# A change to a kernel

A Trainium2 kernel in raw Bass. Each change is traced through the code before it is run; then its result is given, and at the end why.

## The inputs

From the reference program:

~~~python
D_MODEL = 1024
BATCH = 1
SEQ = 128
DEPTH = 2
DEC_BATCH = 1
DEC_SEQ = 512
PAST_LEN = 128
GRID_W = 64
Q_BLOCK = 128
ROPE_THETA = 10000.0
DIFF_HEADS = 4
DIFF_HEAD_DIM = 64
DIFF_V_DIM = 2 * DIFF_HEAD_DIM
DIFF_QK_WIDTH = DIFF_HEADS * 2 * DIFF_HEAD_DIM
DIFF_WIDTH = DIFF_HEADS * DIFF_V_DIM
GQA_HEADS = 8
GQA_KV_HEADS = 2
GQA_HEAD_DIM = 64
GQA_GROUP = GQA_HEADS // GQA_KV_HEADS
GQA_WIDTH = GQA_HEADS * GQA_HEAD_DIM
GQA_KV_WIDTH = GQA_KV_HEADS * GQA_HEAD_DIM
FOURIER_GROUPS = 4
FOURIER_GROUP_DIM = 128
FOURIER_WIDTH = FOURIER_GROUPS * FOURIER_GROUP_DIM
N_BRANCH = 3
BRANCH_WIDTH = 512
IN_SIZES = (DIFF_QK_WIDTH, DIFF_QK_WIDTH, DIFF_WIDTH, GQA_WIDTH, GQA_KV_WIDTH, GQA_KV_WIDTH,
            FOURIER_WIDTH, N_BRANCH * D_MODEL)
IN_COLS = sum(IN_SIZES)
PEER_HEADS = 8
PEER_KEYS = 128
PEER_EXPERTS = PEER_KEYS * PEER_KEYS
PEER_QUERY_DIM = 128
PEER_HALF = PEER_QUERY_DIM // 2
PEER_TOPK = 16
PEER_CHUNK = 128
DEEPNORM_ALPHA = (2 * DEPTH) ** 0.25
def setup_inputs(seed: int = 0) -> dict:
    key = jax.random.key(seed)
    ks = jax.random.split(key, 24)
    def nrm(k, shape, scale):
        return jax.random.normal(k, shape, jnp.float32) * scale
    d = D_MODEL
    return {
        'x_prompt': nrm(ks[0], (BATCH, SEQ, d), 1.0),
        'x_sample': nrm(ks[1], (DEC_BATCH, DEC_SEQ, d), 1.0),
        'cache_diff_k': nrm(ks[2], (DEC_BATCH, DEPTH, PAST_LEN, DIFF_HEADS, 2 * DIFF_HEAD_DIM), 1.0),
        'cache_diff_v': nrm(ks[3], (DEC_BATCH, DEPTH, PAST_LEN, DIFF_HEADS, DIFF_V_DIM), 1.0),
        'cache_gqa_k': nrm(ks[4], (DEC_BATCH, DEPTH, PAST_LEN, GQA_KV_HEADS, GQA_HEAD_DIM), 1.0),
        'cache_gqa_v': nrm(ks[5], (DEC_BATCH, DEPTH, PAST_LEN, GQA_KV_HEADS, GQA_HEAD_DIM), 1.0),
        'c': nrm(ks[6], (DEC_BATCH, d), 1.0),
        'c_ctx': nrm(ks[7], (d,), 1.0),
        'w_mod': nrm(ks[8], (DEPTH, d, 6 * d), 0.5 * d ** -0.5),
        'b_mod': nrm(ks[9], (DEPTH, 6 * d), 0.01),
        'w_in': nrm(ks[10], (DEPTH, d, IN_COLS), d ** -0.5),
        'diff_lam': nrm(ks[11], (DEPTH, 4, DIFF_HEAD_DIM), 0.1),
        'diff_norm_g': 1.0 + nrm(ks[12], (DEPTH, DIFF_V_DIM), 0.01),
        'q_norm_g': 1.0 + nrm(ks[13], (DEPTH, GQA_HEAD_DIM), 0.01),
        'k_norm_g': 1.0 + nrm(ks[14], (DEPTH, GQA_HEAD_DIM), 0.01),
        'w_branch': nrm(ks[15], (DEPTH, N_BRANCH, BRANCH_WIDTH, d), DEEPNORM_BETA * BRANCH_WIDTH ** -0.5),
        'w_out': nrm(ks[16], (DEPTH, d, d), DEEPNORM_BETA * d ** -0.5),
        'ln_g': 1.0 + nrm(ks[17], (DEPTH, 2, d), 0.01),
        'ln_b': nrm(ks[18], (DEPTH, 2, d), 0.01),
        'peer_wq': nrm(ks[19], (DEPTH, d, PEER_HEADS * PEER_QUERY_DIM), d ** -0.5),
        'peer_subkeys': nrm(ks[20], (DEPTH, PEER_HEADS, 2, PEER_KEYS, PEER_HALF), PEER_HALF ** -0.5),
        'peer_u': nrm(ks[21], (DEPTH, PEER_EXPERTS, d), d ** -0.5),
        'peer_v': nrm(ks[22], (DEPTH, PEER_EXPERTS, d), DEEPNORM_BETA),
    }
def setup_inputs(seed=0):
    import zlib
    import numpy as np
    out = dict(_drawn_inputs(seed))
    spreads = {}
    factors = {'cache_diff_k': 7.599,
     'cache_diff_v': 7.265,
     'cache_gqa_k': 8.0,
     'cache_gqa_v': 8.0,
     'b_mod': 3.993,
     'diff_lam': 8.0,
     'diff_norm_g': 8.0,
     'q_norm_g': 8.0,
     'k_norm_g': 5.68}
    for name, (base, spread) in spreads.items():
        noise = np.random.default_rng([zlib.crc32(name.encode()), seed]).standard_normal(out[name].shape)
        drawn = base * np.exp(spread * noise) if base else spread * noise
        out[name] = __import__('jax').numpy.asarray(drawn.astype(out[name].dtype))
    for name, factor in factors.items():
        out[name] = (out[name] * factor).astype(out[name].dtype)
    return out
~~~

## The kernel

This version passes the check below. Parts that the changes do not touch are left out, as marked.

~~~python
from contextlib import ExitStack
from dataclasses import dataclass
import concourse.bass as bass
from concourse import mybir
from concourse.alu_op_type import AluOpType as ALU
F32 = mybir.dt.float32
F32R = mybir.dt.float32r
U32 = mybir.dt.uint32
BF16 = mybir.dt.bfloat16
ACT = mybir.ActivationFunctionType
AX = mybir.AxisListType
P = 128
D = 1024
KC = D // P
LAYERS = 2
NT = 5
T = NT * P
TILES = ((0, 1, 2), (3, 4))
# ... lines 19 to 119 left out
    pm: object
def group_of(t):
    return 0 if t in TILES[0] else 1
def out_step(group, k):
    return (0, 4 * len(TILES[0]))[group] + len(TILES[group]) * k
def layer_at(l, per_layer, n):
    return l * per_layer + n
def trunk(nc, weights, u_rows, v_rows, consts, match_in, x_in, cond, bcol, rows, lnrows, cache_k, cache_v, x_wait,
          y, new_dk, new_dv, new_gk, new_gv, gate_matrix, gate_splits, code_rows):
    ctx = ExitStack()
    with ctx:
        def sem(name):
            return ctx.enter_context(nc.semaphore(name))
        slab_floats = 53200
        slab_at = -(-nc.sbuf_base // 32) * 32
        ctx.enter_context(nc.sbuf_tensor("slab", [P, slab_floats], F32))
        def at(name, shape, offset, dt=F32):
            size = 1
            for s in shape:
                size *= s
            size = size // 2 if dt == BF16 else size
            assert offset + size <= slab_floats, (name, offset, size)
            t = nc.alloc_sbuf_tensor_at(name, [P] + list(shape), dt, offset=slab_at + 4 * offset)
            return t, offset + -(-size // 8) * 8
        o = 0
        const, o = at("const", [NCONST], o)
        row_at = o
        row, o = at("row", [512], o)
        sidx, _ = at("sidx", [NS, P], row_at, U32)
        sgate, _ = at("sgate", [NS, P], row_at + NS * P)
        bc, o = at("bc", [48], o)
        modc, o = at("modc", [48, 2], o)
        cnd, o = at("cnd", [KC, 2], o)
        cnds, o = at("cnds", [KC, 32], o)
        stats, o = at("stats", [NT, 2, 6], o)
        mv, o = at("mv", [NT, 2], o)
# ... lines 156 to 161 stand in the diff
        rinv, o = at("rinv", [4, 2], o)
        rneg, o = at("rneg", [2], o)
        steps_at = o
        steps, _ = at("steps", [TOPK, TOPK], steps_at, BF16)
        o = steps_at + TOPK * TOPK // 2
        masks, o = at("masks", [7], o, U32)
        ring_at = o
        ring, o = at("ring", [RING, SLOT], o)
        ht_at = o
        hT, o = at("hT", [KC, T], o)
        x_at = o
        x, o = at("x", [NT, D], o)
        gate2, o = at("gate2", [2, D], o)
        arena = o
        ring_lo, _ = at("ring_lo", [RING, SLOT], ring_at, F32R)
        hT_lo, _ = at("hT_lo", [KC, T], ht_at, F32R)
        h_hi = [at("h_hi_a", [KC, COLS[0]], x_at, F32R)[0], at("h_hi_b", [KC, COLS[1]], x_at + KC * COLS[0], F32R)[0]]
        def of_group(name, chunks, offset, dt=F32):
            a, t = at(name + "_a", [chunks, COLS[0]], offset, dt)
            b, t = at(name + "_b", [chunks, COLS[1]], t, dt)
            return [a, b], t
        def of_tile(pair, t):
            g = group_of(t)
            return pair[g][:, :, (t - FIRST[g]) * P:(t - FIRST[g]) * P + P]
        z_at = o
        z, o = at("z", [2, NT, 512], o)
        zk, o = at("zk", [NT, P], o)
        q_at = o
        qT, o = of_group("qT", 8, o)
        k_at = o
        kT, o = at("kT", [5, 768], o)
        V, o = at("V", [6, 640], o)
        f_at = o
        fT, o = of_group("fT", 4, o)
        ck_at = o
        ckb, _ = at("ckb", [640], ck_at)
# ... lines 198 to 200 left out
        xn, _ = at("xn", [NT, D], z_at)
# ... lines 202 to 326 left out
        ropes = const[:, C_ROPES:C_ROPES + P].rearrange("p (t f) -> p t f", t=4)
        PS = ctx.enter_context(nc.psum_tensor("PS", [P, 8 * 512], F32))
        def bank(b, a=0, e=512):
            return PS[:, b * 512 + a:b * 512 + e]
        def ln_bank(part, t, h):
            return 4 + (2 * t + h) % 4 if part == 0 else (6, 4, 2, 0, 2)[t] + h
        def query_at(j, size):
            if j < 4:
                return 6 + j // 2, 2 * size * (j % 2)
            return (2 + j % 2 if j < 8 else j % 4), 0
        def merge_banks(group, j):
            n = COLS[group]
            if group == 0:
                return bank(2 * (j % 2), 0, n), bank(2 * (j % 2) + 1, 0, n)
            b = j if j < 4 else j % 2
            return bank(b, 0, n), bank(b, n, 2 * n)
        slot_full = [sem(f"slot_full{i}") for i in range(RING + 1)]
        setup = sem("setup")
        ring_free = sem("ring_free")
        layer_free = sem("layer_free")
        bc_in = sem("bc_in")
        params = sem("params")
        ln1_rows = sem("ln1_rows")
        ln2_rows = sem("ln2_rows")
        kv_stored = sem("kv_stored")
        cond_clear = sem("cond_clear")
        cond_in = sem("cond_in")
        cond_ready = sem("cond_ready")
        mod_full = sem("mod_full")
        mrow_ready = sem("mrow_ready")
        col_full = sem("col_full")
        mod_ready = sem("mod_ready")
        modc_ready = sem("modc_ready")
        diag_ready = sem("diag_ready")
        row_full = sem("row_full")
        row_ready = sem("row_ready")
# ... lines 363 to 368 stand in the diff
        z_full = sem("z_full")
        z_ready = sem("z_ready")
        blk_ready = sem("blk_ready")
        tr_full = sem("tr_full")
        tr_ready = sem("tr_ready")
        f1_full = sem("f1_full")
        f1_ready = sem("f1_ready")
        f2_full = sem("f2_full")
        f2_ready = sem("f2_ready")
        f2_edges = sem("f2_edges")
        lam_sum = sem("lam_sum")
        lam_exp = sem("lam_exp")
        s_full = sem("s_full")
        tail_full = sem("tail_full")
        mx_ready = sem("mx_ready")
        p_ready = sem("p_ready")
        w_ready = sem("w_ready")
        t_full = sem("t_full")
        fifth_ready = sem("fifth_ready")
        pT_ready = sem("pT_ready")
        o_full = sem("o_full")
        o_ready = sem("o_ready")
# ... lines 391 to 397 stand in the diff
        in_hi_ready = sem("in_hi_ready")
        in_lo_ready = sem("in_lo_ready")
        mhi_ready = sem("mhi_ready")
        mhi_full = [sem(f"mhi_full{i}") for i in range(2)]
        hi_stored = [sem(f"hi_stored{i}") for i in range(2)]
        lo_stored = [sem(f"lo_stored{i}") for i in range(2)]
        mlo_ready = sem("mlo_ready")
        olo_ready = sem("olo_ready")
        keys_full = sem("keys_full")
        mT_hi_ready = sem("mT_hi_ready")
        mT_lo_ready = sem("mT_lo_ready")
        mg_full = sem("mg_full")
        sg_ready = sem("sg_ready")
        mg_done = sem("mg_done")
        out_full = sem("out_full")
        out_done = sem("out_done")
        q_full = sem("q_full")
        q_ready = sem("q_ready")
        sc_full = sem("sc_full")
        score_ready = sem("score_ready")
        best_ready = sem("best_ready")
        sif_ready = sem("sif_ready")
        sif16_ready = sem("sif16_ready")
        exp_ready = sem("exp_ready")
        code_ready = sem("code_ready")
        code_away = sem("code_away")
        code_full = [sem(f"code_full{i}") for i in range(2)]
        match_full = sem("match_full")
        matched_a = sem("matched_a")
        matched_b = sem("matched_b")
        table_full = sem("table_full")
        quad_full = sem("quad_full")
        quad_ready = sem("quad_ready")
        g_stored = [sem(f"g_stored{i}") for i in range(2)]
        g_early = sem("g_early")
        g_front = sem("g_front")
# ... lines 434 to 583 left out
                load_g(1, 1)
                store_gates(NB // 2, NB, g_stored[1])
                sp.wait_ge(h_full, layer_at(l, 2 * NB, 2))
                load(l, PEER + RING)
                with sp.Fori(0, NB // 2 - 2) as i:
                    for u in range(4):
                        b2 = u // 2
                        if u % 2 == 0:
                            sp.wait_ge(h_full, l * (2 * NB) + i * 4 + 2 * (b2 + 2))
                        else:
                            sp.wait_ge(v_full, l * NB + i * 2 + (b2 + 1))
                        sp.dma_start(ring[:, (RING + 1 + u) % RING, :],
                                     weights[bass.ds(l * PER_LAYER + i * 4 + (PEER + RING + 1 + u), 1)]
                                     .rearrange("o p f -> (o p) f")
                                     ).then_inc(slot_full[(RING + 1 + u) % RING], 16)
                        if u % 2 == 0:
                            if u == 0:
                                sp.wait_ge(g_stored[1], layer_at(l, 16 * ND, 16 * ND))
                            sp.wait_ge(weighed, l * NB + i * 2 + (b2 + 1))
                            load_g(i * 2 + (2 + b2), b2)
                for s in range(2 * NB - 3, 2 * NB):
                    old = s - RING
                    if old % 2:
                        sp.wait_ge(h_full, layer_at(l, 2 * NB, 2 * ((old + 1) // 2 + 1)))
                    else:
                        sp.wait_ge(v_full, layer_at(l, NB, old // 2))
                    load(l, PEER + s)
                    if s < 2 * NB - 1:
                        b = s - (2 * NB - 3) + NB - 2
                        sp.wait_ge(weighed, layer_at(l, NB, b - 1))
                        load_g(b, b % 2)
            for t in range(NT):
                sp.wait_ge(layer_done, t + 1)
                sp.dma_start(y[t], x[:, t, :]).then_inc(y_stored, 16)
            sp.wait_ge(y_stored, 16 * NT)
        @block.gpsimd
# ... lines 620 to 626 stand in the diff
                    return ap[l:l + 1]
                pool.dma_start(bc[:, :], one(bcol).rearrange("o p n -> (o p) n")).then_inc(bc_in, 16)
                if l:
                    pool.wait_ge(got_used, N_GATHER * l)
                pool.dma_start(row[:, :], one(rows).rearrange("o n -> (o n)").partition_broadcast(P)).then_inc(params, 16)
                pool.dma_start(ckb[:, :], one(cache_k).rearrange("o p n -> (o p) n")).then_inc(params, 16)
# ... lines 633 to 639 stand in the diff
                    nc.gpsimd.tensor_tensor(ring_lo[:, p, :], ring[:, p, :], in_hi[k % 2][:, :].bitcast(F32),
                                            ALU.subtract).then_inc(in_lo_ready, 1)
                pool.wait_ge(blk_ready, layer_at(l, N_BLK, 2))
                pool.dma_start(one(new_gk).rearrange("o p n -> (o p) n"), zk[:, 0, :]).then_inc(kv_stored, 16)
                pool.wait_ge(z_ready, layer_at(l, N_Z, 5 * 9))
                pool.dma_start(one(new_dk).rearrange("o p n -> (o p) n"), z[:, 0, 0, :]).then_inc(kv_stored, 16)
                pool.dma_start(one(new_dv).rearrange("o p n -> (o p) n"), V[:, 0, 0:512]).then_inc(kv_stored, 16)
                pool.dma_start(one(new_gv).rearrange("o p n -> (o p) n"), V[:, 0, 512:640]).then_inc(kv_stored, 16)
                def slot_lo(g):
                    n = split_slot(0, g)
                    pool.wait_ge(mhi_ready, layer_at(l, N_MHI, g + 1))
                    nc.gpsimd.tensor_tensor(slot_lo_at(n), slot_at(n), mhi[g % 2][:, :].bitcast(F32),
                                            ALU.subtract).then_inc(mlo_ready, 1)
                for g in range(10):
                    slot_lo(g)
                pool.wait_ge(row_full, layer_at(l, 2, 2))
                pool.dma_start(lnr[:, :, :], lnrows[l * 2:l * 2 + 1].rearrange("o a n -> (o a n)")
                               .partition_broadcast(P)).then_inc(ln1_rows, 16)
                for g in range(10, 12):
                    slot_lo(g)
                for group in range(2):
                    pool.wait_ge(mg_full, layer_at(l, N_MG, 24 * group + 24))
                    for t in TILES[group]:
                        pool.dma_start(x_mix[:, t, :], x_wait[l, t] if l else x_in[t]).then_inc(x_back[t], 16)
                pool.wait_ge(out_full, layer_at(l, N_OUT, N_OUT))
                pool.dma_start(match[:, :, :].rearrange("p a k -> p (a k)").bitcast(F32), match_in).then_inc(table_full, 16)
                for t in range(NS + 1, NT):
                    pool.wait_ge(sif_ready, layer_at(l, NT, t + 1))
                    nc.gpsimd.tensor_copy(sif16[:, :, :, :], sif[:, :, :].unsqueeze(3).broadcast_to([P, 16, TOPK, TOPK])
                                          ).then_inc(sif16_ready, 1)
                pool.wait_ge(g_stored[0], layer_at(l, 16 * ND, 16 * ND))
                def gather(phase, k):
                    n = phase * P + k
                    if n == GB // 2:
                        pool.wait_ge(g_stored[1], layer_at(l, 16 * ND, 16 * ND - 16))
                        pool.wait_ge(g_early, 16 * (l + 1))
                        pool.wait_ge(g_front, 16 * (l + 1))
                    if n >= GB:
                        pool.wait_ge(got_used, layer_at(l, N_GATHER, n - GB + 1))
                    pool.indirect_dma_start(
                        out=got[n % GB], out_offset=None,
                        in_=u_rows[:, :] if phase % 2 == 0 else v_rows[:, :],
                        in_offset=bass.IndirectOffsetOnAxis(ap=sidx[:, phase // 2, k:k + 1], axis=0),
                    ).then_inc(got_full[n % GB], 16)
                for phase in range(PHASES):
                    if phase % 2 == 0:
                        pool.wait_ge(sidx_ready, layer_at(l, NS, phase // 2 + 1))
                    for k in range(P):
                        gather(phase, k)
                pool.wait_ge(v_full, layer_at(l, NB, NB))
                pool.dma_start(lnr2[:, :, :], lnrows[l * 2 + 1:l * 2 + 2].rearrange("o a n -> (o a n)")
                               .partition_broadcast(P)).then_inc(ln2_rows, 16)
            pool.wait_ge(kv_stored, 64 * LAYERS)
        @block.tensor
        def _(pe):
            mm = nc.tensor.matmul
            def group(out, pairs):
                for n, (a, b) in enumerate(pairs):
                    last = mm(out, a, b, start=(n == 0), stop=(n == len(pairs) - 1))
                return last
            def turn(out, in_):
                return nc.tensor.transpose(out, in_, ident)
            def mod_product(slot_w, out):
                w = slot_w.rearrange("p (k n) -> p k n", k=KC)
                for c in range(KC):
                    g = c % 4
# ... lines 706 to 712 stand in the diff
                    mm(out, a_hi, b_lo, start=False, stop=False)
                    return mm(out, a_lo, b_hi, start=False, stop=final)
                def modulation(slot, out):
                    wait_slot(pe, l, slot)
                    mod_product(slot_at(slot), out)
                def mod_columns(n, rows, b):
                    pe.wait_ge(mrow_ready, n)
                    for k in range(8):
                        last = turn(bank(b + k // 4, k % 4 * P, k % 4 * P + P), rows[:, k * P:k * P + P])
                    last.then_inc(col_full, 1)
                for k in range(FIRST_MODS):
# ... lines 724 to 729 stand in the diff
                    for t in tiles:
                        pe.wait_ge(xn_ready, layer_at(l, 10, 5 * part + t + 1))
                        for h in range(2):
                            j = 10 * part + 2 * t + h
                            if part == 0 and t >= 2:
                                if h == 0:
                                    pe.wait_ge(hT_ready, layer_at(l, N_HT, t - 1))
                                else:
                                    pe.wait_ge(hT_vector, layer_at(l, N_HTV, t - 1))
                            for c in range(4):
                                last = turn(bank(ln_bank(part, t, h), c * P, c * P + P),
                                            src[:, t - first, (4 * h + c) * P:(4 * h + c + 1) * P])
                            last.then_inc(xT_full, 1)
                ln_turn(0, xn, range(3))
                def modulations(k):
                    if k in COLUMNS_AFTER:
                        mod_columns(layer_at(l, N_COL, COLUMNS_AFTER[k] + 1), mrow, 6)
                    for n in range(16):
                        if IN_SLOT[k] < MOD2_SLOT[n] <= IN_SLOT[k] + MODS_AFTER[k]:
                            if n % 4 == 0 and n:
                                pe.wait_ge(modc_ready, layer_at(l, 4, n // 4))
                            modulation(MOD2_SLOT[n], bank(6 + n % 4 // 2, 256 * (n % 2), 256 * (n % 2) + 256))
                def project(k, turns=()):
                    pe.wait_ge(in_lo_ready, layer_at(l, N_IN, k + 1))
                    w_hi = in_hi[k % 2][:, :].rearrange("p (k n) -> p k n", k=KC)
                    w_lo = ring_lo[:, POSITION[IN_SLOT[k]], :].rearrange("p (k n) -> p k n", k=KC)
                    for t in range(NT):
                        j = 5 * k + t
                        if k == 0:
                            pe.wait_ge(h_lo_ready, layer_at(l, NT, t + 1))
                        if j >= 4:
                            pe.wait_ge(z_ready, layer_at(l, N_Z, j - 3))
                        for c in range(KC):
                            last = three(bank(j % 4, 0, 256), of_tile(h_hi, t)[:, c, :], hT_lo[:, c, t * P:t * P + P],
                                         w_hi[:, c, :], w_lo[:, c, :], c == 0, c == KC - 1)
                        last.then_inc(z_full, 1)
                        if k == 0 and t < 2:
                            ln_turn(0, xn, [t + 3])
# ... lines 768 to 953 left out
                def project_out(grp):
                    pe.wait_ge(mg_done, layer_at(l, N_MG, 24 * grp + 23))
                    tiles = TILES[grp]
# ... lines 957 to 1149 left out
        def _(act):
            A = nc.scalar.activation
            act.wait_ge(cond_in, 16)
            act.wait_ge(cond_clear, 1)
            A(cnds[:, :, 0:2], cnd[:, :, :], ACT.Silu).then_inc(cond_ready, 1)
            def mod_rows(slots, n, dst, src):
                act.wait_ge(mod_full, slots)
                if n is not None:
                    act.wait_ge(col_full, n)
                nc.scalar.copy(dst, src).then_inc(mrow_ready, 1)
            with act.Fori(0, LAYERS) as l:
                def root(k, n, n0=0):
                    act.wait_ge(var_ready, layer_at(l, N_STD, k + 1))
                    A(std[:, n0:n], var[:, n0:n], ACT.Sqrt).then_inc(std_ready, 1)
                def modulate(part, tiles):
                    for t in tiles:
                        s = 0 if t == 0 else 1
                        for h in range(1 if part == 0 else 2):
                            j = 10 * part + 2 * t + h
                            act.wait_ge(xT_full, layer_at(l, N_XT, j + 1))
                            b = ln_bank(part, t, h)
                            for c in range(4):
                                k = 4 * h + c
                                q = 24 * part + k
                                last = A(hT[:, k, t * P:t * P + P], bank(b, c * P, c * P + P), ACT.Identity,
                                         bias=modc[:, q, s:s + 1], scale=modc[:, q + 8, s:s + 1])
                            last.then_inc(hT_ready, 1)
                def in_slot_hi(k):
                    if k < N_IN:
                        wait_slot(act, l, IN_SLOT[k])
                        nc.scalar.copy(in_hi[k % 2][:, :], ring[:, POSITION[IN_SLOT[k]], :]).then_inc(in_hi_ready, 1)
                act.wait_ge(acc_taken, l + 1)
                for n in range(2):
                    mod_rows(layer_at(l, N_MOD, 4 * n + 4), None, mrow_first[n][:, :], PS[:, 1024 * n:1024 * n + 1024])
                root(0, NT)
                in_slot_hi(0)
                act.wait_ge(mod_ready, layer_at(l, 2, 1))
                for t in range(NT):
# ... lines 1188 to 1197 stand in the diff
                A(lamw[:, 2:4], lamw[:, 0:2], ACT.Exp).then_inc(lam_exp, 1)
                def project(k, turns=()):
                    for t in range(NT):
                        for args in turns[t] if turns else ():
                            qk_out(*args)
                        j = 5 * k + t
                        act.wait_ge(z_full, layer_at(l, N_Z, j + 1))
                        src = bank(j % 4, 0, 256)
                        if k < 2:
                            dst = z[:, 0, t, :].rearrange("p (c v d) -> p c v d", c=4, v=2)[:, :, k, :]
                            last = nc.scalar.copy(dst, src.rearrange("p (c d) -> p c d", c=4))
                        elif k == 2:
                            nc.scalar.copy(zk[:, t, :], src[:, 0:P])
                            last = nc.scalar.copy(V[:, t, 512:640], src[:, P:256])
                        else:
                            n = (k - 3) // 2
                            cols = slice(256 * ((k - 3) % 2), 256 * ((k - 3) % 2) + 256)
                            dst = [z[:, 1, t, cols], z[:, 0, t, cols], V[:, t, cols], z[:, 1, t, cols]][n]
                            last = nc.scalar.copy(dst, src)
                        last.then_inc(z_ready, 1)
                    in_slot_hi(k + 2)
                    for n, after in ((2, 1), (3, 4), (4, 7), (5, 9)):
                        if k == after:
                            mod_rows(layer_at(l, N_MOD, 4 * n + 4), layer_at(l, N_COL, n), mrow[:, :], PS[:, 3072:4096])
                tr = [0]
                def qk_out(dst, n, scale=1.0):
                    j = tr[0]
                    act.wait_ge(tr_full, layer_at(l, N_TR, j + 1))
                    src = bank(4 + j % 2, 0, n * P)
                    if dst.ndim == 3:
                        src = src.rearrange("p (c n) -> p c n", c=n)
                    if scale == 1.0:
                        nc.scalar.copy(dst, src).then_inc(tr_ready, 1)
                    else:
                        nc.scalar.mul(dst, src, scale).then_inc(tr_ready, 1)
                    tr[0] += 1
# ... lines 1234 to 1276 left out
                def exps(g):
# ... lines 1278 to 1281 left out
                    for m in range(2):
                        last = A(prob[:, g % 2, m, 0:w], PS[:, s0 + m * 640:s0 + m * 640 + w], ACT.Exp,
                                 bias=nbias[:, g % 2, m:m + 1], scale=-1.0, accum_out=rsum[:, g % 2, m:m + 1])
# ... lines 1285 to 1320 left out
                def sigmoids(group, j):
# ... lines 1322 to 1324 left out
                    A(sg[:, j % 2, 0:COLS[group]], merge_banks(group, j)[1], ACT.Sigmoid).then_inc(sg_ready, 1)
# ... lines 1326 to 1345 left out
                def exp_best(t, b):
                    act.wait_ge(best_ready, l * NT + t + 1)
                    A(b.pw[:, :, :], b.pv[:, :, :], ACT.Exp).then_inc(exp_ready, 1)
                slot_hi(0, 1)
                for j in range(24):
                    if j == 8:
                        for t in range(NT):
                            act.wait_ge(br_full, layer_at(l, N_BR, t + 1))
                            for g in range(2):
                                if t in TILES[g]:
# ... lines 1356 to 1366 left out
                for t in TILES[0]:
                    root(3 + t, t + 1, t)
                for t in TILES[0]:
# ... lines 1370 to 1417 left out
                def one_hot(t, n, side):
# ... lines 1419 to 1423 left out
                    A(h[:, side, :, :].rearrange("p k n -> p (k n)"), bank(4 + side), ACT.Relu
# ... lines 1425 to 1457 left out
                def gelu(b, buf_wait=True):
                    for j in range(2):
# ... lines 1460 to 1462 left out
                        A(act_g[:, j, :], bank(j, 0, TD), ACT.Gelu).then_inc(gelu_ready, 1)
# ... lines 1464 to 1468 left out
                def picked_gelu(s):
                    act.wait_ge(picked_ready, layer_at(l, NS, s + 1))
                    A(weight[:, :], picked[:, :], ACT.Gelu).then_inc(picked_act, 1)
                def block_of(i, u):
                    b = i * 2 + u
                    gelu(b)
                    split_hi((3 + 2 * u) % RING, i + (3 + 2 * u) // RING)
                    weight_hi(b, u)
                    split_hi((4 + 2 * u) % RING, i + (4 + 2 * u) // RING)
                act.wait_ge(g_stored[0], layer_at(l, 16 * ND, 16 * ND))
                split_hi(2, 0)
                gelu(0, False)
                split_hi(3, 0)
                weight_hi(0, 0)
                split_hi(0, 1)
                block_of(0, 1)
                for phase in range(PHASES):
                    first, final = phase * TURNS, phase * TURNS + TURNS
                    with act.Fori(max(first, 1), min(final, NB // 2 - 1)) as i:
                        for u in range(2):
                            block_of(i, u)
                    if phase % 2 == 0:
                        picked_gelu(phase // 2)
                gelu(NB - 2)
                split_hi(3, NB // 2 - 1)
                weight_hi(NB - 2, 0)
                gelu(NB - 1)
                weight_hi(NB - 1, 1)
                root(13, NT)
        @block.vector
        def _(dve):
            tt, ts_, copy = nc.vector.tensor_tensor, nc.vector.tensor_scalar, nc.vector.tensor_copy
            stt = nc.vector.scalar_tensor_tensor
            reduce = nc.vector.tensor_reduce
            nc.vector.memset(cnds[:, :, :], 0.0).then_inc(cond_clear, 1)
            for _ in range(2):
                nc.vector.memset(lamw[:, 10:11], 0.0).then_inc(ring_free, 1)
                dve.drain()
            nc.vector.memset(lamw[:, 10:11], 0.0).then_inc(acc_taken, 1)
            dve.wait_ge(setup, 16)
# ... lines 1509 to 1515 stand in the diff
                def statistics(src, tiles=range(NT), all_of=None):
                    for t in tiles:
                        for h in range(2):
                            nc.vector.bn_stats(stats[:, t, h, :], src[:, t, 512 * h:512 * h + 512])
                    aggregate(tiles if all_of is None else all_of)
                def aggregate(tiles=range(NT)):
                    a, e = tiles[0], tiles[-1] + 1
                    dve.drain()
                    for t in tiles:
                        nc.vector.bn_aggr(mv[:, t, :], stats[:, t, :, :].rearrange("p a b -> p (a b)"))
                    dve.drain()
                    ts_(var[:, a:e], mv[:, a:e, 1], EPS, None, ALU.add).then_inc(var_ready, 1)
                def inverse_root(k, tiles=range(NT)):
                    a, e = tiles[0], tiles[-1] + 1
                    root_wait(k)
                    nc.vector.reciprocal(rstd[:, a:e], std[:, a:e])
                    dve.drain()
                def h_low(t):
                    ts = slice(t * P, t * P + P)
                    dve.wait_ge(h_hi_ready, layer_at(l, NT, t + 1))
                    tt(hT_lo[:, :, ts], hT[:, :, ts], of_tile(h_hi, t).bitcast(F32), ALU.subtract).then_inc(h_lo_ready, 1)
                def normalise(t, dst):
                    return ts_(dst, x[:, t, :], mv[:, t, 0:1], rstd[:, t:t + 1], ALU.subtract, ALU.mult)
                def post_norm(src, rows_sb, tiles, done=None):
                    for t in tiles:
                        stt(x[:, t, :], src[:, t, :], mv[:, t, 0:1], rows_sb[:, 0, :], ALU.subtract, ALU.mult)
                    dve.drain()
                    for t in tiles:
                        last = stt(x[:, t, :], x[:, t, :], rstd[:, t:t + 1], rows_sb[:, 1, :], ALU.mult, ALU.add)
                        if done is not None:
                            last.then_inc(done, 1)
                def mod_add(n):
                    dve.wait_ge(col_full, layer_at(l, N_COL, n + 1))
                    at_bank = 2 * n if n < 2 else 6
                    parts = PS[:, 512 * at_bank:512 * at_bank + 1024].rearrange("p (q g r) -> p q r g", q=8, g=4)[:, :, 0:2, :]
                    cols, more = modc[:, 8 * n:8 * n + 8, :], bc[:, 8 * n:8 * n + 8].unsqueeze(2).broadcast_to([P, 8, 2])
                    reduce(cols, parts, AX.X, ALU.add)
                    dve.drain()
                    if n == 1:
                        stt(cols, cols, 1.0, more, ALU.add, ALU.add).then_inc(mod_ready, 1)
                    else:
                        last = tt(cols, cols, more, ALU.add)
                        if n:
# ... lines 1559 to 1569 stand in the diff
                    for c in range(4):
                        k = 4 + c
                        s = 0 if t == 0 else 1
                        last = ts_(hT[:, k, t * P:t * P + P], bank(4 + (2 * t + 1) % 4, c * P, c * P + P),
                                   modc[:, k + 8, s:s + 1], modc[:, k, s:s + 1], ALU.mult, ALU.add)
                    last.then_inc(hT_vector, 1)
                    dve.drain()
                    if t:
                        h_low(t - 1)
                h_low(NT - 1)
                dve.wait_ge(params, layer_at(l, 16 * PARAM_DMAS, 16 * PARAM_DMAS))
                lv = row[:, 0:256].rearrange("p (a b d) -> p a b d", a=2, b=2)
                tt(lamp[:, :, :], lv[:, :, 0, :], lv[:, :, 1, :], ALU.mult)
                dve.drain()
                reduce(lamw[:, 0:2], lamp[:, :, :], AX.X, ALU.add).then_inc(lam_sum, 1)
                dve.wait_ge(lam_exp, l + 1)
                tt(lamw[:, 4:5], lamw[:, 2:3], lamw[:, 3:4], ALU.subtract)
                copy(lamw[:, 6:7], const[:, bass.ds(l * 2 + (C_LAM + 1), 1)])
                dve.drain()
                tt(lamw[:, 4:5], lamw[:, 4:5], const[:, bass.ds(l * 2 + C_LAM, 1)], ALU.add)
                dve.drain()
                ts_(lamw[:, 5:6], lamw[:, 4:5], -1.0, None, ALU.mult)
                def rotary(v, heads):
                    e = v.rearrange("p t h (f two) -> p t h f two", two=2)
                    xe, xo = e[:, :, :, :, 0], e[:, :, :, :, 1]
                    c = ropec.unsqueeze(2).broadcast_to([P, 4, heads, 32])
                    s = ropes.unsqueeze(2).broadcast_to([P, 4, heads, 32])
                    r = [rot[:, n, 0:4 * heads * 32].rearrange("p (t h f) -> p t h f", t=4, h=heads) for n in range(4)]
                    tt(r[0], xe, c, ALU.mult)
                    tt(r[1], xo, s, ALU.mult)
                    tt(r[2], xe, s, ALU.mult)
                    tt(r[3], xo, c, ALU.mult)
                    dve.drain()
                    tt(xe, r[0], r[1], ALU.subtract)
                    return tt(xo, r[2], r[3], ALU.add)
                gq = z[:, 0, :, :].rearrange("p t (h d) -> p (t h) d", d=64)
# ... lines 1606 to 1616 left out
                nc.vector.reciprocal(rstd[:, 0:50], std[:, 0:50])
                dve.drain()
                for v, n0, n, g0 in ((gq, 0, 40, 256), (gk, 40, 10, 320)):
                    tt(v, v, rstd[:, n0:n0 + n].unsqueeze(2).broadcast_to([P, n, 64]), ALU.mult)
# ... lines 1621 to 1652 left out
                def weights_of(g):
# ... lines 1654 to 1663 left out
                    stt(rneg[:, b:b + 1], rinv[:, q, 1:2], lamw[:, 5:6], rsum[:, 0, 0:1], ALU.mult, ALU.mult)
# ... lines 1665 to 1667 left out
                    stt(wd[:, b, 0:w], prob[:, 0, 1, 0:w], rneg[:, b:b + 1], prob[:, 0, 0, 0:w],
# ... lines 1669 to 1722 left out
                def mixed_in(group, j):
                    tiles = TILES[group]
# ... lines 1725 to 1732 left out
                    stt(x_mix[:, t, cols], x_mix[:, t, cols], ALPHA, otmp[:, j % 2, :], ALU.mult, ALU.add).then_inc(out_done, 1)
# ... lines 1734 to 1755 left out
                nc.vector.reciprocal(rstd[:, 0:20], std[:, 0:20])
                dve.drain()
                ts_(rstd[:, 0:20], rstd[:, 0:20], lamw[:, 6:7], None, ALU.mult)
                dve.drain()
                gated(0, 2)
                tt(dv4, dv4, rstd[:, 0:20].rearrange("p (t h) -> p t h", t=NT).unsqueeze(3).broadcast_to([P, NT, 4, P]),
# ... lines 1762 to 1779 left out
                for t in TILES[0]:
                    renormed(t, 3 + t)
                    aggregate([t])
                for t in TILES[0]:
                    inverse_root(6 + t, [t])
                    normalise(t, xn2[:, t, :]).then_inc(xn_ready, 1)
# ... lines 1786 to 1838 left out
                def places(b):
# ... lines 1840 to 1850 left out
                    stt(r, g, -16.0, flat, ALU.mult, ALU.add)
# ... lines 1852 to 1974 left out
                normalise(3, xn2[:, 0, :]).then_inc(xn_ready, 1)
# ... lines 1976 to 1978 left out
                normalise(4, xn2[:, 1, :]).then_inc(xn_ready, 1)
# ... lines 1980 to 2003 left out
                def rows_of(phase, turn, c):
# ... lines 2005 to 2009 left out
                    if phase % 2 == 0:
                        hs = hT[:, :, s * P:s * P + P]
                        stt(b3, b3, 1.0, hs, ALU.mult, ALU.mult,
                            accum_out=pick16[:, c:c + 1]).then_inc(got_used, 1)
                    else:
                        stt(sums[c % 4], b3, weight16[:, c:c + 1], sums[c % 4], ALU.mult, ALU.add).then_inc(got_used, 1)
# ... lines 2016 to 2039 left out
                def mix_row(t):
# ... lines 2041 to 2047 left out
                    stt(x[:, t, :], x[:, t, :], ALPHA, acc[:, 0, :], ALU.mult, ALU.add)
# ... lines 2049 to 2086 left out
                for t in range(ND):
                    stt(x[:, NS + t, :], x[:, NS + t, :], ALPHA, mixed[:, t, :], ALU.mult, ALU.add)
# ... lines 2089 to 2168 left out
def build(nc):
    def dram(name, shape, kind):
        return nc.dram_tensor(name, shape, F32, kind=kind).ap()
    ins = {n: dram(n, s, "ExternalInput") for n, s in (
        ("weights", (LAYERS * PER_LAYER, P, SLOT)), ("u_rows", (LAYERS * EXPERTS, D)),
        ("v_rows", (LAYERS * EXPERTS, D)), ("consts", (P, NCONST)), ("match_in", (P, 512)), ("x_in", (NT, P, D)),
# ... lines 2175 to 2180 left out
    x_wait = dram("x_wait", (LAYERS, NT, P, D), "Internal")
    gate_splits = dram("gate_splits", (2 * N_SPLITS, P, SLOT), "Internal")
    code_rows = dram("code_rows", (P // 4, P, P // 2), "Internal")
    trunk(nc, **ins, **outs, gate_matrix=gate_matrix, x_wait=x_wait, gate_splits=gate_splits, code_rows=code_rows)
def layouts(np, i):
# ... lines 2186 to 2189 left out
    return {
# ... lines 2191 to 2196 left out
        "x_in": np.concatenate([i["x_prompt"].reshape(1, P, D), i["x_sample"].reshape(4, P, D)], 0),
# ... lines 2198 to 2218 left out
~~~

## The check

Each version is built for the chip and then run in the instruction-level simulator with its race detector on. The run must end, and the outputs must be finite and agree with the reference within bounds. A version can fail by a data race, a semaphore race, a deadlock, NaN or inf, wrong values, a read of memory that it has not written, or a refusal by the build. The simulator fills memory that was never written with NaN and refuses most reads of bytes that still belong to an earlier tile.

## Change 1, to the kernel above

~~~diff
--- before.py
+++ after.py
@@ -156,6 +156,7 @@
         var, o = at("var", [64], o)
         std, o = at("std", [64], o)
         rstd, o = at("rstd", [64], o)
+        shift, o = at("shift", [NT], o)
         lamw, o = at("lamw", [16], o)
         nbias, o = at("nbias", [2, 2], o)
         rsum, o = at("rsum", [2, 2], o)
@@ -363,6 +364,7 @@
         var_ready = sem("var_ready")
         std_ready = sem("std_ready")
         xn_ready = sem("xn_ready")
+        shift_ready = sem("shift_ready")
         xT_full = sem("xT_full")
         hT_ready = sem("hT_ready")
         hT_vector = sem("hT_vector")
@@ -391,7 +393,7 @@
         dn_ready = sem("dn_ready")
         br_full = sem("br_full")
         br_ready = sem("br_ready")
-        x_away = sem("x_away")
+        x_away = [sem(f"x_away{g}") for g in range(2)]
         x_back = [sem(f"x_back{t}") for t in range(NT)]
         h_hi_ready = sem("h_hi_ready")
         h_lo_ready = sem("h_lo_ready")
@@ -620,7 +622,7 @@
         def _(pool):
             pool.dma_start(cnd[:, :, :], cond.rearrange("p (k s) -> p k s", s=2)).then_inc(cond_in, 16)
             for t in range(NT):
-                pool.dma_start(x[:, t, :], x_in[t]).then_inc(x_away, 16)
+                pool.dma_start(x[:, t, :], x_in[t]).then_inc(x_away[group_of(t)], 16)
             pool.dma_start(const[:, :], consts).then_inc(setup, 16)
             for l in range(LAYERS):
                 def one(ap):
@@ -633,7 +635,7 @@
                 pool.dma_start(V[:, 5, :], one(cache_v).rearrange("o p n -> (o p) n")).then_inc(params, 16)
                 for t in range(NT if l else 0):
                     pool.wait_ge(layer_free, NT * (l - 1) + t + 1)
-                    pool.dma_start(x_wait[l, t], x[:, t, :]).then_inc(x_away, 16)
+                    pool.dma_start(x_wait[l, t], x[:, t, :]).then_inc(x_away[group_of(t)], 16)
                 for k in range(N_IN):
                     p = POSITION[IN_SLOT[k]]
                     pool.wait_ge(in_hi_ready, layer_at(l, N_IN, k + 1))
@@ -706,7 +708,6 @@
                     last = mm(out[32 * g:32 * g + 32, :], cnds[:, c, :], w[:, c, :], start=(c < 4), stop=(c >= 4))
                 last.then_inc(mod_full, 1)
             pe.wait_ge(cond_ready, 1)
-            pe.wait_ge(setup, 16)
             with pe.Fori(0, LAYERS) as l:
                 def three(out, a_hi, a_lo, b_hi, b_lo, first, final):
                     mm(out, a_hi, b_hi, start=first, stop=False)
@@ -724,6 +725,8 @@
                     if k == 4:
                         pe.wait_ge(acc_taken, l + 1)
                     modulation(k, PS[:, 256 * k:256 * k + 256])
+                    if k == 5:
+                        pe.wait_ge(setup, 16)
                     if k in (5, 7):
                         mod_columns(layer_at(l, N_COL, k // 7 + 1), mrow_first[k // 7], 2 * (k // 7))
                 def ln_turn(part, src, tiles, first=0):
@@ -1188,10 +1191,17 @@
                     modulate(0, [t])
                     act.drain()
                     if t == 0:
-                        act.wait_ge(x_away, layer_at(l, 16 * NT, 16 * NT))
-                        act.wait_ge(xn_ready, layer_at(l, 10, NT))
+                        act.wait_ge(x_away[0], layer_at(l, 16 * len(TILES[0]), 16 * len(TILES[0])))
+                        act.wait_ge(xn_ready, layer_at(l, 10, 3))
+                    if t == 3:
+                        act.wait_ge(x_away[1], layer_at(l, 16 * len(TILES[1]), 16 * len(TILES[1])))
                     act.wait_ge(hT_vector, layer_at(l, N_HTV, t + 1))
                     nc.scalar.copy(of_tile(h_hi, t), hT[:, :, t * P:t * P + P]).then_inc(h_hi_ready, 1)
+                    if t == 0:
+                        act.wait_ge(shift_ready, l + 1)
+                    if t < 2:
+                        A(xn[:, t + 3, :], x[:, t + 3, :], ACT.Identity, bias=shift[:, t + 3:t + 4],
+                          scale=rstd[:, t + 3:t + 4]).then_inc(xn_ready, 1)
                     if t == 2:
                         in_slot_hi(1)
                 act.wait_ge(lam_sum, l + 1)
@@ -1509,7 +1519,8 @@
             for j in range(7):
                 nc.vector.memset(masks[:, j:j + 1], 1 << j)
             copy(steps[:, :, :], iota[:, 0:TOPK].unsqueeze(2).broadcast_to([P, TOPK, TOPK]))
-            dve.wait_ge(x_away, 16 * NT)
+            for g in range(2):
+                dve.wait_ge(x_away[g], 16 * len(TILES[g]))
             for l in range(LAYERS):
                 def root_wait(k):
                     dve.wait_ge(std_ready, layer_at(l, N_STD, k + 1))
@@ -1559,11 +1570,13 @@
                             last.then_inc(modc_ready, 1)
                 statistics(x)
                 inverse_root(0)
-                for t in range(NT):
+                for t in range(2):
                     normalise(t, xn[:, t, :]).then_inc(xn_ready, 1)
+                stt(shift[:, :], mv[:, :, 0], -1.0, rstd[:, 0:NT], ALU.mult, ALU.mult).then_inc(shift_ready, 1)
                 dve.wait_ge(bc_in, 16 * (l + 1))
                 for n in range(2):
                     mod_add(n)
+                normalise(2, xn[:, 2, :]).then_inc(xn_ready, 1)
                 dve.drain()
                 for t in range(NT):
                     dve.wait_ge(xT_full, layer_at(l, N_XT, 2 * t + 2))
~~~

### Trace

1. Inventory.
 - New SBUF tile `shift` [NT], 5 floats rounded to 8, between `rstd` and `lamw`.
 - New semaphore `shift_ready`. `x_away` becomes two, indexed by `group_of(t)`.
 - Pool: input loads and layer-1 stores to `x_wait` increment `x_away[group_of(t)]`.
 - PE: the `setup` wait moves from before the loop to k == 5, ahead of `mod_columns`.
 - ACT: waits on `x_away[0]` and `xn_ready` 3 at t == 0, and on `x_away[1]` at t == 3. It writes `xn[:, 3]` and `xn[:, 4]` from `x`, `shift`, `rstd`, and increments `xn_ready`.
 - DVE: waits on both `x_away`, normalises tiles 0 and 1, writes `shift`, runs two `mod_add`, then normalises tile 2.

2. `x_away` counts. Tiles 0, 1, 2 give 48 to `x_away[0]`; tiles 3, 4 give 32 to `x_away[1]`. DVE waits 48 and 32, all increments then issued. ACT at l = 0 waits `layer_at(0, 48, 48)` = 48 and 32; at l = 1 it waits 96 and 64, reached by the three and two stores. Full totals are always waited for, so no partial DMA count can satisfy them. Can layer-1 increments meet a layer-0 wait? Each store follows `pool.wait_ge(layer_free, NT * (l - 1) + t + 1)`, a count of the finished layer, behind ACT's layer-0 waits. The counts are sound. Any use of `x_away` in left-out lines cannot be seen.

3. PE and `setup`. What does PE read from `const` before k == 5? `mod_product` uses `cnds` and the slot; `turn` uses `ident`, first needed in `mod_columns`. At k == 5 the new wait precedes `mod_columns(layer_at(l, N_COL, 0 + 1), ...)`. In layer 1 the value 16 is already met. Pool issues the `const` load before its layer loop, with no wait on PE, so no cycle arises.

4. `xn_ready` now has two incrementing engines. At l = 0, DVE makes 1 and 2, then 3 after `mod_add(1)`. ACT waits `layer_at(l, 10, 3)` = 3 before its own increments 4 and 5. PE's waits for tiles 0, 1, 2 are 1, 2, 3, so only DVE can meet them; tiles 3 and 4 need 4 and 5, made by ACT. Could DVE's part-1 increment be the 4th? It follows the attention work, and the DVE tile loop itself waits `xT_full` 10 for tile 4, which PE gives after its wait for 5. So DVE's sixth is ordered behind. At l = 1 the values are 13, 14, 15 on the same chain.

5. Overlay of `h_hi` on `x`. `h_hi_a` covers 8 × 384 = 3072 floats, exactly x tiles 0 to 2; `h_hi_b` covers the 2048 floats of tiles 3 and 4. At t == 0 ACT's copy writes columns 0..127 of each chunk of `h_hi_a`, touching all of x tiles 0 to 2. Their last readers are DVE `normalise` 0, 1, 2 (count 3 waited) and the DMA stores (`x_away[0]` waited). Then ACT reads x[3] at t = 0 and x[4] at t = 1, still untouched, since `h_hi_a` ends at 3072. At t = 3 ACT overwrites them: its own reads are earlier in its strict FIFO, with `act.drain()` between; the stores are covered by `x_away[1]`; DVE's `bn_stats` reads precede the increment of `shift_ready`. No gap is left.

6. Operands of the new ACT instruction. `shift[:, :]` is [P, 5] = mean × −1 × rstd, from `mv[:, :, 0]` and `rstd[:, 0:NT]`, equal shapes. Is `rstd` landed before the same-engine read? `inverse_root` ends with `dve.drain()`, and `mv` was drained before `var`. ACT waits `shift_ready` l + 1, which covers both `shift` and `rstd`. Result: x·rstd − mean·rstd = (x − mean)·rstd. The Trainium skill (ScalarE: Activation LUTs) gives func(scale·in + bias) with [128, 1] pointer operands as a fused multiply-add, so the value differs from DVE's only by rounding. `ACT.Identity` with pointer bias and scale is the form in `modulate`, legal on fp32 SBUF.

7. Is `rstd` or `shift` overwritten too soon? DVE's next visible write is `reciprocal(rstd[:, 0:50], ...)`, after the tile loop, where `h_low(2)` waits `h_hi_ready` 3. ACT issues that copy after both new activations and completes in order. `shift` is rewritten only in layer 1, far behind.

8. The destination `xn[:, 3:5]`, floats 3072..5119 of the z area. Who used it at the end of layer 0? DVE wrote these same bytes at this place without another wait, so DVE already stood behind the users; ACT inherits this through `shift_ready`, issued later than the layer start. In the layer, ACT's `project` writes `z[:, 0, t]` first (floats 0..2559), and the `z[:, 1, ...]` half only at k ≥ 3, long after PE's turns of tiles 3 and 4 in k == 0.

9. Cycle search. DVE's two `mod_add` wait `col_full`, for which PE needs `mrow_ready` from ACT's `mod_rows`, run before ACT's tile loop, and PE's first columns need no `xn`. ACT's `root(0, NT)` waits `var_ready`, produced before. So DVE reaches tile 2 and count 3. PE turns tile 2 after `hT_ready` 1 and `hT_vector` 1. ACT t = 0: `modulate` done, which gives `hT_ready` 1 before the `xn_ready` wait; `hT_vector` 1 comes from DVE after `xT_full` 2. ACT then writes xn[3]. PE project t = 0 needs `h_lo_ready` 1: DVE at t = 1 runs `h_low(0)` after `xT_full` 4, available. PE then turns tile 3 with count 4 present. ACT t = 1 needs only `xT_full` 3 and `hT_vector` 2, then gives count 5. PE project t = 1 needs `h_lo_ready` 2 from DVE at t = 2, `xT_full` 6, present. Tile 4 follows; ACT t = 3 and 4 need 7 and 9. The ring never closes.

10. DVE neighbours. `normalise(2)` reads `mv` and `rstd`, which `mod_add` leaves alone; it writes `modc`. x[2] is untouched until ACT has count 3. `dve.drain()` follows. PSUM banks are unchanged.

11. Space. Growth is 8 floats, 32 bytes; the arena's end and the limit of 53200 floats depend on left-out lines, so no total can be formed. Two extra semaphores join the list.

12. Weighing. No fault follows from the printed lines. The riskiest access is ACT's read of x[3] and x[4] beside the `h_hi` overlay, closed by `h_hi_a` ending at float 3072 and by the `act.drain()` ahead of the copy at t == 3; next is the shared `xn_ready`, closed by `act.wait_ge(xn_ready, layer_at(l, 10, 3))`. Remaining doubt lies in the unseen arena total and unseen users of `x_away`. The forecast is a pass.

Verdict before the run: it passes the check (chance of passing: 88 in 100).

### Result

The version passed the check.

## Why change 1 passed

A near version failed with a semaphore race:

~~~text
SemaphoreRace: Activation (I-22816) waits for semaphore $156 x_away >= 128, which can be met by Pool (I-3498) (incremented it to 96), Pool (I-3500) (incremented it to 112), Pool (I-3502) (incremented it to 128) and also by Pool (I-3502) (incremented it to 128), Pool (I-3504) (incremented it to 144), Pool (I-3506) (incremented it to 160): on hardware the wait may pass after either.
~~~

From that version to this one:

~~~diff
--- before.py
+++ after.py
@@ -394,5 +394,5 @@
         br_full = sem("br_full")
         br_ready = sem("br_ready")
-        x_away = sem("x_away")
+        x_away = [sem(f"x_away{g}") for g in range(2)]
         x_back = [sem(f"x_back{t}") for t in range(NT)]
         h_hi_ready = sem("h_hi_ready")
@@ -623,5 +623,5 @@
             pool.dma_start(cnd[:, :, :], cond.rearrange("p (k s) -> p k s", s=2)).then_inc(cond_in, 16)
             for t in range(NT):
-                pool.dma_start(x[:, t, :], x_in[t]).then_inc(x_away, 16)
+                pool.dma_start(x[:, t, :], x_in[t]).then_inc(x_away[group_of(t)], 16)
             pool.dma_start(const[:, :], consts).then_inc(setup, 16)
             for l in range(LAYERS):
@@ -636,5 +636,5 @@
                 for t in range(NT if l else 0):
                     pool.wait_ge(layer_free, NT * (l - 1) + t + 1)
-                    pool.dma_start(x_wait[l, t], x[:, t, :]).then_inc(x_away, 16)
+                    pool.dma_start(x_wait[l, t], x[:, t, :]).then_inc(x_away[group_of(t)], 16)
                 for k in range(N_IN):
                     p = POSITION[IN_SLOT[k]]
@@ -1192,8 +1192,8 @@
                     act.drain()
                     if t == 0:
-                        act.wait_ge(x_away, layer_at(l, 16 * NT, 16 * 3))
+                        act.wait_ge(x_away[0], layer_at(l, 16 * len(TILES[0]), 16 * len(TILES[0])))
                         act.wait_ge(xn_ready, layer_at(l, 10, 3))
                     if t == 3:
-                        act.wait_ge(x_away, layer_at(l, 16 * NT, 16 * NT))
+                        act.wait_ge(x_away[1], layer_at(l, 16 * len(TILES[1]), 16 * len(TILES[1])))
                     act.wait_ge(hT_vector, layer_at(l, N_HTV, t + 1))
                     nc.scalar.copy(of_tile(h_hi, t), hT[:, :, t * P:t * P + P]).then_inc(h_hi_ready, 1)
@@ -1520,5 +1520,6 @@
                 nc.vector.memset(masks[:, j:j + 1], 1 << j)
             copy(steps[:, :, :], iota[:, 0:TOPK].unsqueeze(2).broadcast_to([P, TOPK, TOPK]))
-            dve.wait_ge(x_away, 16 * NT)
+            for g in range(2):
+                dve.wait_ge(x_away[g], 16 * len(TILES[g]))
             for l in range(LAYERS):
                 def root_wait(k):
~~~

The easiest place to break was ACT's wait at t == 0, before its `h_hi` copy overwrites x tiles 0 to 2 while Pool's stores to `x_wait` may still read them. What keeps it right is `act.wait_ge(x_away[0], layer_at(l, 16 * len(TILES[0]), 16 * len(TILES[0])))`. In layer 1 it asks for 96, which is 48 from the loads plus 48 from three stores: everything group 0 can have added by then. Tiles 3 and 4 add to `x_away[1]`, and ACT asks for its full 64 at t == 3.

The near version put all five transfers on one semaphore and waited for `layer_at(l, 16 * NT, 16 * 3)`, 80 + 48 = 128 in layer 1. The message shows 128 met by the Pool increments to 96, 112 and 128, and also by those to 128, 144 and 160. With five stores in flight, increments of tiles 3 and 4 can stand in for those of tiles 0 to 2.

The rule comes from the skill page on DMA: up to 16 engines finish independently, and two DMAs in flight that share a semaphore can fill each other's count. The message applies it here. The resulting overwrite of x on a chip was not run.

The other new risk, ACT's late read of x[3] and x[4], is closed by `h_hi_a` ending at float 3072 and by the `act.drain()` between that read and the copy at t == 3.

The trace in hindsight. Step 2 decided it: every `x_away` wait takes the full total of its group, 48 and 32, then 96 and 64. These numbers recount correctly, and so do 3072 in step 5, the `xn_ready` values in step 4 and the waits in step 9. Step 8 rested on a guess: that DVE "already stood behind the users" of the z area at the end of layer 0 is inferred from the earlier code, with those lines left out. Step 11 formed no space total and took the semaphore count partly on trust. The pass settles for the checker the arena space, the semaphore count and possible unseen users of `x_away`.

To carry over. When a wait on a semaphore shared by several DMAs in flight is moved to cover only the first few of them, check whether the later ones can fill the count. It is sound where each separately awaited group has its own semaphore and the wait takes that group's full total.
